# A change to a kernel

A Trainium2 kernel in Tile for eight cores. Each change is traced through the code before it is run; then its result is given, and at the end why.

## The inputs

From the reference program:

~~~python
D_MODEL = 1024
BATCH = 1
SEQ = 1024
DEPTH = 1
CHUNK = 64
D_MIX = D_MODEL
RET_WIDTH = D_MIX // 2
RET_HEADS = 4
RET_DK = RET_WIDTH // RET_HEADS
RET_DV = RET_WIDTH // RET_HEADS
ROPE_BASE = 10000.0
GLA_WIDTH = D_MIX - RET_WIDTH
GLA_HEADS = 4
GLA_KEY_WIDTH = GLA_WIDTH // 2
GLA_DK = GLA_KEY_WIDTH // GLA_HEADS
GLA_DV = GLA_WIDTH // GLA_HEADS
GLA_GATE_RANK = 16
GLA_GATE_TAU = 16.0
D_FF = 4 * D_MODEL
LN_EPS = 1e-5
DEEPNORM_ALPHA = (2.0 * DEPTH) ** 0.25
DEEPNORM_BETA = (8.0 * DEPTH) ** -0.25
IN_SPLITS = (RET_WIDTH, RET_WIDTH, RET_WIDTH, RET_WIDTH,
             GLA_KEY_WIDTH, GLA_KEY_WIDTH, GLA_WIDTH, GLA_WIDTH, GLA_GATE_RANK)
D_IN_PROJ = sum(IN_SPLITS)
VALUE_SLOTS = (2, 6)
kernel_name = 'hybrid_retention_gla_deepnorm_adaln'
_first_inputs = setup_float32
_narrow_inputs = setup_float32
~~~

The reference program's inputs, by name, type and shape, before any split over the cores:

~~~text
x: bfloat16 [1, 1024, 1024]
c: bfloat16 [1, 1024]
w_ada: bfloat16 [1, 1024, 6144]
b_ada: bfloat16 [1, 6144]
w_in: bfloat16 [1, 1024, 3600]
ret_norm_w: bfloat16 [1, 512]
gla_gate_w: bfloat16 [1, 16, 256]
gla_gate_b: bfloat16 [1, 256]
gla_norm_w: bfloat16 [1, 512]
w_out: bfloat16 [1, 1024, 1024]
ln1_w: bfloat16 [1, 1024]
ln1_b: bfloat16 [1, 1024]
w_ff1: bfloat16 [1, 1024, 4096]
w_ff2: bfloat16 [1, 4096, 1024]
ln2_w: bfloat16 [1, 1024]
ln2_b: bfloat16 [1, 1024]
~~~

## The kernel

This version passes the check below. Parts that the changes do not touch are left out, as marked.

~~~python
import collections
import functools
import math
import numpy as np
import ml_dtypes
import concourse.bass as bass
import concourse.tile as tile
from concourse import mybir
from concourse.libnrt import (
    PhysicalAddress,
    get_dma_mask_from_physical,
    logical_to_physical_core_id,
)
BF = mybir.dt.bfloat16
F32 = mybir.dt.float32
U16 = mybir.dt.uint16
ACTF = mybir.ActivationFunctionType
ALU = mybir.AluOpType
POOL = mybir.EngineType.Pool
NCORES = 8
ALPHA = 2.0 ** 0.25
EPS = 1e-5
CLAMP = 85.0 * 16.0
def input_shard_spec():
    tok = ("core_a", "core_b")
    return {
        "x": (None, tok, None),
        "w_ff1": (None, None, "hbm"),
# ... lines 29 to 37 left out
def _phys(node, logical):
    return logical_to_physical_core_id(logical, node, trn_type="TRN2")
@functools.cache
def _engines(node, base, src, dsts):
    ps = _phys(node, base + src)
    legal = []
    for d in dsts:
        m = get_dma_mask_from_physical(ps, _phys(node, base + d))
        legal.append([e for e in range(16) if m >> e & 1])
    taken = [[] for _ in dsts]
    free = set(range(16))
    far = [i for i in range(len(dsts)) if len(legal[i]) < 16]
    near = [i for i in range(len(dsts)) if len(legal[i]) == 16]
    for group in (far, near):
        pool = [e for e in range(16) if e in free and all(e in legal[i] for i in group)]
        for n, i in enumerate(group):
            k = len(pool) // len(group)
            taken[i] = pool[n * k : n * k + k]
            free -= set(taken[i])
    return tuple(sum(1 << e for e in t) for t in taken)
def _tables():
    f = np.float32
# ... lines 60 to 64 left out
    same = (s_ // 64) == (t_ // 64)
    before = (s_ // 64) < (t_ // 64)
# ... lines 67 to 85 left out
            tab[r, :, 23 + 2 * s] = 1 - blocks[s]
            ang = (g * 256 + blocks[s] * 128 + t)[:, None].astype(f) * inv[None, :].astype(f)
            rope[:, s, 0] = np.cos(ang)
            rope[:, s, 1] = np.sin(ang)
        tab[r, :, 288:416] = rope.reshape(128, 256).view(f)
    seg = (s_ // 32) == (t_ // 32)
    lower = seg & (s_ <= t_)
    upper = seg & (s_ > t_)
    m1 = (lower | ((same | before) & ~seg)).astype(np.uint16)
    m2 = upper.astype(np.uint16)
    ident = np.eye(128, dtype=bf).view(np.uint16)
    return tab, np.concatenate([ident, m1, m2], 1)
def kernel(tc, ins, outs):
    nc = tc.nc
    out = outs[0]
    PE, ACT, DVE, GP, SP = nc.tensor, nc.scalar, nc.vector, nc.gpsimd, nc.sync
    tab_np, con_np = _tables()
    tab_d = nc.inline_tensor(tab_np, name="rank_tab")
    con_d = nc.inline_tensor(con_np, name="const_tab")
    pid = nc.sync.partition_id()
    hh = pid % 2
    oh = 1 - hh
    gg = pid // 2
    x, c, w_ada, b_ada, w_in = ins["x"], ins["c"], ins["w_ada"], ins["b_ada"], ins["w_in"]
    w_out, w_ff1, w_ff2 = ins["w_out"], ins["w_ff1"], ins["w_ff2"]
    from contextlib import ExitStack
    with ExitStack() as st:
        cp = st.enter_context(tc.tile_pool(name="const", bufs=1))
        wk = st.enter_context(tc.tile_pool(name="work", bufs=2))
        sm = st.enter_context(tc.tile_pool(name="small", bufs=4))
        pacc = st.enter_context(tc.tile_pool(name="pacc", bufs=4, space=bass.MemoryType.PSUM))
        ptr = st.enter_context(tc.tile_pool(name="ptr", bufs=2, space=bass.MemoryType.PSUM))
        po = st.enter_context(tc.tile_pool(name="po", bufs=1, space=bass.MemoryType.PSUM))
        def T(shape, dt, name):
            return cp.tile(shape, dt, name=name)
        ovl = st.enter_context(tc.tile_pool(name="ovl", bufs=1))
        def V(shape, dt, name, off):
            return ovl.tile(shape, dt, name=name, offset=off * 1024)
        modA = T([128, 8, 2], F32, "modA")
        modB = T([128, 8, 4], F32, "modB")
        urec = T([128, 3, 386], BF, "urec")
        mixR = T([128, 4, 128], BF, "mixR")
        hF = [[T([128, 16, 128], BF, f"hF{b}{i}") for i in range(2)] for b in range(2)]
        u2R = T([128, 8, 128], BF, "u2R")
        x1o = T([128, 4, 256], F32, "x1o")
        stR = [T([128, 18], F32, f"stR{e}") for e in range(4)]
        og = [T([128, 2, 1024], BF, f"og{e}") for e in range(4)]
        shared = [modA, modB, urec, mixR, u2R, x1o, *hF[0], *hF[1], *stR, *og]
        cc = st.enter_context(
            tc.collective(
                replica_groups=[list(range(8))],
                shared_outs=[t[:] for t in shared],
                sems=19,
            )
        )
        S_MODA, S_MODB, S_ST, S_MIX, S_U2, S_X1, S_H00, S_H01, S_H10, S_H11, S_DONE, *S_Z = cc.sems
        S_S, S_O = S_Z[:4], S_Z[4:]
        def arms():
            for arm in tc.SwitchCoreId([POOL], n=512):
                rank = arm.logical % 8
                yield arm.node_id_4, arm.logical - rank, rank
        def send(node, base, rank, sem, items, done=None):
            masks = _engines(node & 1, base, rank, tuple(d for d, _, _ in items))
            tr = []
            for (d, src, dst), m in zip(items, masks):
                pa = PhysicalAddress.from_phys(_phys(node & 1, base + d))
                tr.append(
                    bass.RemoteDMATransfer(
                        dma_engine_mask=m,
                        srcs=[src],
                        dsts=[bass.Dst(dst, rid=pa.rid, pnc=pa.pnc, write_sem=sem.sem)],
                    )
                )
            cc.remote_dma_fused(tr, local_sem=done)
            return [bin(m).count("1") for m in masks]
        def exchange(sem, inc, acquire, plan):
            for node, base, rank in arms():
                send(node, base, rank, sem, plan(rank))
            if inc:
                cc.wait_inc(sem, inc, acquire=acquire)
        E_ = mybir.EngineType
        st.enter_context(tc.manual_schedule(engines={E_.PE, E_.SP, E_.Pool, E_.DVE, E_.Activation}))
        NOP = 64
        ACT.preload_act_table_set("natural_log_exp_and_others")
        c_sb = T([128, 8], BF, "c_sb")
        ACT.dma_start(c_sb[:], c[0, :].rearrange("(p k) -> p k", p=128))
        con = T([128, 384], U16, "con")
        ACT.dma_start(con[:], con_d[:, :])
        x_sb = V([128, 2, 1024], BF, "x_sb", 40)
        for b, off in enumerate((oh, hh)):
            SP.dma_start(x_sb[:, b, :], x[0, bass.ds(off * 128, 128), :])
        warm = T([128, 512], BF, "warm")
        GP.memset(warm[:], 0.0)
        epst = T([128, 1], F32, "epst")
        GP.memset(epst[:], EPS)
        sgl = T([128, 2, 2, 128], BF, "sgl")
        GP.memset(sgl[:], 0.0)
        urx = T([128, 3, 256], BF, "urx")
        GP.memset(urx[:], 0.0)
        us = T([128, 386], BF, "us")
        uf = T([128, 2, 512], BF, "uf")
        GP.memset(uf[:, :, 256:512], 0.0)
        wA = V([128, 8, 256], BF, "wA", 0)
        ada = w_ada[0].rearrange("(p k) n -> p k n", p=128)
        for k in range(0, 8, 4):
            SP.dma_start(wA[:, k : k + 4, :], ada[:, k : k + 4, bass.ds(pid * 256, 256)])
        ident = con[:, 0:128].bitcast(BF)
        gmask = con[:, 128:384].rearrange("p (m t) -> p m t", m=2)
        bA = T([128, 2], BF, "bA")
        SP.dma_start(bA[:], b_ada[0, bass.ds(pid * 256, 256)].rearrange("(t p) -> p t", p=128), allow_slow_non_contiguous=True)
        wi = w_in[0].rearrange("(k p) n -> p k n", p=128)
        def load(dst, src, n, step):
            for k in range(0, n, step):
                SP.dma_start(dst[:, k : k + step], src(k, k + step))
        w_glr = T([128, 240], BF, "w_glr")
        GP.memset(w_glr[:, 128:240], 0.0)
        GP.dma_start(w_glr[:, 0:128].rearrange("p (k n) -> p k n", k=8), wi[:, :, 3584:3600])
        w_gqk = [V([128, 8, 128], BF, f"w_gqk{j}", 4 - 4 * j) for j in range(2)]
        load(w_gqk[0], lambda a, b: wi[:, a:b, bass.ds(hh * 128 + 2048, 128)], 8, 4)
        gate_w = T([16, 128], BF, "gate_w")
        GP.dma_start(gate_w[:], ins["gla_gate_w"][0])
        gate_b = T([128, 1], BF, "gate_b")
        GP.dma_start(gate_b[:], ins["gla_gate_b"][0, :].rearrange("(p o) -> p o", o=1))
        load(w_gqk[1], lambda a, b: wi[:, a:b, bass.ds(hh * 128 + 2304, 128)], 8, 2)
        w_rqk = V([128, 8, 2, 256], BF, "w_rqk", 16)
        w_v = V([128, 8, 2, 256], BF, "w_v", 8)
        w_g = V([128, 8, 2, 256], BF, "w_g", 24)
        for j in range(2):
            load(w_rqk[:, :, j, :], lambda a, b: wi[:, a:b, bass.ds(hh * 256 + 512 * j, 256)], 8, 4)
        tab = T([128, 416], F32, "tab")
        SP.dma_start(tab[:], tab_d[bass.ds(pid, 1)].rearrange("o p n -> p (o n)"))
        rmask = tab[:, 32:288].rearrange("p (j t) -> p j t", j=2)
        rope = tab[:, 288:416].bitcast(BF).rearrange("p (b s c) -> p b s c", b=2, s=2)
        for j in range(2):
            load(w_v[:, :, j, :], lambda a, b: wi[:, a:b, bass.ds(hh * 256 + (1024 + 1536 * j), 256)], 8, 4)
        for j in range(2):
            load(w_g[:, :, j, :], lambda a, b: wi[:, a:b, bass.ds(hh * 256 + (1536 + 1536 * j), 256)], 8, 4)
        wB = V([128, 8, 512], BF, "wB", 32)
        load(wB, lambda a, b: ada[:, a:b, bass.ds(pid * 512 + 2048, 512)], 8, 1)
        bB = T([128, 4], BF, "bB")
        SP.dma_start(bB[:], b_ada[0, bass.ds(pid * 512 + 2048, 512)].rearrange("(t p) -> p t", p=128), allow_slow_non_contiguous=True)
        wn = T([128, 512], BF, "wn")
        for i, nm in enumerate(("ret_norm_w", "gla_norm_w")):
            SP.dma_start(wn[:, 256 * i : 256 * i + 256], ins[nm][0:1, :].broadcast_to([128, 256]))
        SP.nop(cycle_cnt=1400)
        wo = V([128, 8, 1024], BF, "wo", 55)
        wov = w_out[0].rearrange("(a h b p) n -> p a h b n", a=2, h=2, b=2, p=128)
        for ri, rv in ((1, oh), (0, hh)):
            for a in range(2):
                for b in range(2):
                    for ci in range(2):
                        SP.dma_start(
                            wo[:, 4 * ri + 2 * a + b, 512 * ci : 512 * ci + 512],
                            wov[:, a, bass.ds(rv, 1), b, 512 * ci : 512 * ci + 512].rearrange("p o n -> p (o n)"),
# ... lines 240 to 242 left out
        for ci in range(2):
            cs_ = slice(512 * ci, 512 * ci + 512)
            SP.dma_start(l1w[:, cs_], ins["ln1_w"][0:1, cs_].broadcast_to([128, 512]))
            SP.dma_start(l1b[:, cs_], ins["ln1_b"][0:1, cs_].broadcast_to([128, 512]))
        wf1 = T([128, 8, 2048], BF, "wf1")
        f1v = w_ff1[0].rearrange("(k p) n -> p k n", p=128)
        for q in range(4):
            for k in range(8):
                SP.dma_start(wf1[:, k, 512 * q : 512 * q + 512], f1v[:, k, 512 * q : 512 * q + 512])
                SP.nop(cycle_cnt=NOP)
        LO, HI = slice(0, 64), slice(64, 128)
        l2h = V([128, 2, 256], BF, "l2h", 58)
        for i, nm in enumerate(("ln2_w", "ln2_b")):
            for c, pr in enumerate((LO, HI)):
                SP.dma_start(l2h[pr, i, :], ins[nm][0:1, 256 * c : 256 * c + 256].broadcast_to([64, 256]))
        def dummy(n):
            ps = pacc.tile([128, 512], F32, name="acc")
            for _ in range(n):
                PE.matmul(ps[:], lhsT=warm[:, 0:128], rhs=warm[:, 0:512], start=True, stop=True)
        def rsqrt(dst, var, scale=1.0, bias=None):
            l_ = sm.tile(list(dst.shape), F32, name="rs_l")
            ACT.activation(l_[:], var, ACTF.Ln, scale=scale, bias=0.0 if bias is None else bias)
            ACT.activation(dst, l_[:], ACTF.Exp, scale=-0.5)
        dummy(8)
        cs = T([128, 8], BF, "cs")
        ce = sm.tile([128, 8], F32, name="ce")
# ... lines 269 to 273 left out
        def ada_mm(w, n):
            ps = pacc.tile([128, 512], F32, name="acc")
            for j in range(n):
                for k in range(8):
                    PE.matmul(ps[:, j : j + 1], lhsT=w[:, k, 128 * j : 128 * j + 128], rhs=cs[:, k : k + 1], start=k == 0, stop=k == 7)
            return ps
        xn = V([128, 2, 1024], BF, "xn", 44)
        D1 = 1.0 / 1024.0
        def sq(dst, src):
            jk = wk.tile([128, 1024], BF, name="xh")
            ACT.activation(jk[:, 0 : src.shape[-1]], src, ACTF.Square, scale=1.0 / 32.0, accum_out=dst)
        def rstd(m, q0, q1, nm):
            nv = sm.tile([128, 1], F32, name="nv" + nm)
            DVE.scalar_tensor_tensor(nv[:], m, m, q0, ALU.mult, ALU.subtract)
            rs = sm.tile([128, 1], F32, name="rs" + nm)
            rsqrt(rs[:], nv[:], scale=-1.0, bias=q1)
            return rs
        def norm_x(b, m, rs):
            DVE.tensor_scalar(xn[:, b, :], x_sb[:, b, :], m[:, 0:1], rs[:], ALU.subtract, ALU.mult)
        s6 = sm.tile([128, 12], F32, name="s6")
        for i in range(2):
            DVE.bn_stats(s6[:, 6 * i : 6 * i + 6], x_sb[:, 0, 512 * i : 512 * i + 512])
        mvx = sm.tile([128, 2], F32, name="mv")
        DVE.bn_aggr(mvx[:], s6[:])
        sx1 = sm.tile([128, 2], F32, name="sx1")
        sq(sx1[:, 1:2], x_sb[:, 1, :])
        jk = wk.tile([128, 1024], BF, name="xh")
        DVE.tensor_scalar(jk[:], x_sb[:, 1, :], D1, None, ALU.mult, ALU.add, accum_out=sx1[:, 0:1])
        rsx = sm.tile([128, 1], F32, name="rs")
        rsqrt(rsx[:], mvx[:, 1:2], bias=epst[:])
# ... lines 304 to 306 left out
        ps = ada_mm(wA, 2)
        norm_x(0, mvx, rsx)
        DVE.tensor_tensor(mA[:], ps[:, 0:2], bA[:], ALU.add)
        exchange(S_MODA, 16, [modA[:]], lambda r: [(d, mA[:], modA[:, r, :]) for d in range(8)])
        norm_x(1, mx1, rsx1)
        pts = [ptr.tile([128, 4, 256], BF, name="tr") for _ in range(2)]
# ... lines 313 to 319 left out
        mAf = modA[:].rearrange("p r t -> p (r t)")
        DVE.tensor_scalar(sc1[:], mAf[:, 8:16], 1.0, None, ALU.add)
        uT = V([128, 8, 256], BF, "uT", 48)
        KO = (0, 4, 1, 5, 2, 6, 3, 7)
        for kt in KO:
            if kt < 4:
                DVE.tensor_scalar(uT[:, kt, :], pts[kt // 4][:, kt % 4, :], sc1[:, kt : kt + 1], mAf[:, kt : kt + 1], ALU.mult, ALU.add)
            else:
                ACT.activation(uT[:, kt, :], pts[kt // 4][:, kt % 4, :], ACTF.Identity, bias=mAf[:, kt : kt + 1], scale=sc1[:, kt : kt + 1])
        ps = pacc.tile([128, 512], F32, name="acc")
        gqk_ps = pacc.tile([128, 512], F32, name="acc")
# ... lines 331 to 337 left out
        zp = pacc.tile([128, 512], F32, name="acc")
# ... lines 339 to 342 left out
        zm = T([128, 256], F32, "zm")
        DVE.tensor_scalar(zm[:], zp[:, 0:256], gbf[:], 0.0, ALU.add, ALU.min)
        za = T([128, 256], F32, "za")
        ACT.activation(za[:], zp[:, 0:256], ACTF.Abs, bias=gbf[:])
        ACT.activation(za[:], za[:], ACTF.Exp, scale=-1.0)
        ACT.activation(za[:], za[:], ACTF.Ln, bias=1.0)
        gqk = T([128, 2, 256], BF, "gqk")
        ACT.activation(gqk[:].rearrange("p a b -> p (a b)"), gqk_ps[:], ACTF.Copy)
        gq, gk = gqk[:, 0, :], gqk[:, 1, :]
        bb = T([128, 2, 128], F32, "bb")
        for b in range(2):
            DVE.tensor_tensor_scan(bb[:, b, :], zm[:, 128 * b : 128 * b + 128], za[:, 128 * b : 128 * b + 128], 0.0, ALU.add, ALU.subtract)
        I16 = 1.0 / 16.0
        bend = T([128, 2], F32, "bend")
# ... lines 357 to 361 left out
        for i in range(2):
            DVE.tensor_scalar(ea[:, 2 * i : 2 * i + 2], tab[:, 22 + 2 * i : 24 + 2 * i], bend[:, 1 - i : 2 - i], None, ALU.mult)
        DVE.tensor_tensor(ea[:, 4:5], bend[:, 0:1], bend[:, 1:2], ALU.add)
        dec = T([128, 5], F32, "dec")
        ACT.activation(dec[:], ea[:], ACTF.Exp)
# ... lines 367 to 370 left out
        b8 = bb[:].rearrange("p b (c s) -> p (b c) s", c=4)
        DVE.tensor_tensor(dd[:, 2, :].rearrange("p (b t) -> p b t", b=8), b8, b8[:, :, 15:16].broadcast_to([128, 8, 32]), ALU.subtract)
        DVE.tensor_scalar(dd[:, 2, :], dd[:, 2, :], CLAMP, -CLAMP, ALU.min, ALU.max)
        DVE.tensor_tensor(dd[:, 0, :].rearrange("p (b t) -> p b t", b=2), bb[:], bb[:, :, 63:64].broadcast_to([128, 2, 128]), ALU.subtract)
        DVE.tensor_tensor(dd[:, 1, :].rearrange("p (b t) -> p b t", b=4), b4, b4[:, :, 31:32].broadcast_to([128, 4, 64]), ALU.subtract)
        ks = T([128, 4, 128], BF, "ks")
        DVE.tensor_tensor(ks[:, 0:2, :], gk.rearrange("p (b t) -> p b t", b=2), es[:], ALU.mult)
# ... lines 378 to 386 left out
        for b in range(2):
            ps = pacc.tile([128, 512], F32, name="acc")
            for j in range(2):
                for k in range(8):
                    PE.matmul(ps[:, 256 * j : 256 * j + 256], lhsT=uT[:, k, 128 * b : 128 * b + 128], rhs=w_rqk[:, k, j, :], start=k == 0, stop=k == 7)
            ACT.activation(rqs[:, b, :], ps[:], ACTF.Copy)
            if b == 0:
                ACT.activation(ep[:], dd[:, 2, :], ACTF.Exp, scale=I16)
                ACT.activation(em[:], dd[:, 2, :], ACTF.Exp, scale=-I16)
            else:
                ACT.activation(dd[:, 0:2, :], dd[:, 0:2, :], ACTF.Abs)
                ACT.activation(el[:], dd[:, 0:2, :], ACTF.Exp, scale=-I16)
            X = rqs[:, b, :].rearrange("p (j s c) -> p j s c", j=4, s=2)
            cosb = rope[:, b, 0, :].unsqueeze(1).broadcast_to([128, 8, 64])
            sinb = rope[:, b, 1, :].unsqueeze(1).broadcast_to([128, 4, 64])
            ra = wk.tile([128, 512], BF, name="ra")
            DVE.tensor_tensor(ra[:].rearrange("p (j c) -> p j c", j=8), rqs[:, b, :].rearrange("p (j c) -> p j c", j=8), cosb, ALU.mult)
            rb = wk.tile([128, 4, 2, 64], BF, name="rb")
# ... lines 405 to 416 left out
        def prod(t_, a, e):
            DVE.tensor_tensor(t_, a, e, ALU.mult)
        def prod_tile(name):
            return T([128, 256], BF, name)
# ... lines 421 to 431 left out
        def kd_own(b):
            for j in range(2):
                GP.tensor_scalar(kd[:, b, 0, j, :], qk[:, b, 256 + 128 * j : 384 + 128 * j], tab[:, j : j + 1], None, ALU.mult)
        def v_mm(b):
            ps = pacc.tile([128, 512], F32, name="acc")
            for j in range(2):
                for k in range(8):
                    PE.matmul(ps[:, 256 * j : 256 * j + 256], lhsT=uT[:, k, 128 * b : 128 * b + 128], rhs=w_v[:, k, j, :], start=k == 0, stop=k == 7)
            return ps
        def v_evac(b, ps):
            s2 = sm.tile([128, 2], F32, name="vsum")
            for j in range(2):
                ACT.activation(v[:, b, 128 * j : 128 * j + 128], ps[:, 128 * j : 128 * j + 128], ACTF.Copy, accum_out=s2[:, j : j + 1])
            ACT.activation(v[:, b, 256:512], ps[:, 256:512], ACTF.Copy)
            DVE.tensor_scalar(s2[:], s2[:], 1.0 / 128.0, None, ALU.mult)
            for j in range(2):
                o_ = v[:, b, 128 * j : 128 * j + 128]
                DVE.tensor_scalar(o_, o_, s2[:, j : j + 1], None, ALU.subtract)
        def qk_tr(b):
            pt = ptr.tile([128, 4, 256], BF, name="tr")
            for j in range(4):
                PE.transpose(pt[:, j, 0:128], qk[:, b, 128 * j : 128 * j + 128], ident)
            return pt
        def qk_evac(b, pt):
            ACT.activation(qkT[:, b], pt[:, :, 0:128], ACTF.Copy)
        def gla_scores():
            ps = [po.tile([128, 512], F32, name=f"o{j}") for j in range(2)]
# ... lines 459 to 477 left out
        def gla_mask(j, ps):
            for m in range(2):
                DVE.copy_predicated(sgl[:, j], gmask[:, m, :].unsqueeze(1).broadcast_to([128, 2, 128]), ps[:, 256 * m : 256 * m + 256].rearrange("p (b t) -> p b t", b=2))
        ps = v_mm(0)
        pt = ptr.tile([128, 4, 256], BF, name="tr")
# ... lines 483 to 488 left out
        qd = V([128, 2, 3, 2, 128], BF, "qd", 16)
        def decay_q(eng, b, i):
            for j in range(2):
                sc = tab[:, 10 + 6 * b + 2 * i + j : 11 + 6 * b + 2 * i + j]
                if eng is ACT:
                    ACT.activation(qd[:, b, i, j, :], qkT[:, b, j, :], ACTF.Copy, scale=sc)
                else:
                    eng.tensor_scalar(qd[:, b, i, j, :], qkT[:, b, j, :], sc, None, ALU.mult)
        decay_q(ACT, 0, 0)
        kd_own(0)
        ps = v_mm(1)
# ... lines 500 to 502 left out
        def gates_mm(b, ps, js=(0, 1)):
            for j in js:
                for k in range(8):
                    PE.matmul(ps[:, 256 * j : 256 * j + 256], lhsT=uT[:, k, 128 * b : 128 * b + 128], rhs=w_g[:, k, j, :], start=k == 0, stop=k == 7)
        def gates_clamp(b, ps):
            DVE.tensor_scalar(gcs[:, b, :], ps[:], -60.0, None, ALU.max)
        def gates_act(b):
            ge = wk.tile([128, 512], F32, name="y")
            return (
                lambda: ACT.activation(ge[:], gcs[:, b, :], ACTF.Exp, scale=-1.0),
                lambda: ACT.activation(ge[:], ge[:], ACTF.Ln, bias=1.0),
                lambda: ACT.activation(sg[:, b, :], ge[:], ACTF.Exp, scale=-1.0),
            )
        def gates_w(b):
            gw = wk.tile([128, 512], BF, name="mx")
            GP.tensor_tensor(gw[:], gcs[:, b, :], wn[:], ALU.mult)
            return gw
# ... lines 520 to 523 left out
        ur = pacc.tile([128, 512], F32, name="acc")
        ug = pacc.tile([128, 512], F32, name="acc")
        g_ps0 = pacc.tile([128, 512], F32, name="acc")
# ... lines 527 to 540 left out
        def st_plan(r):
            g, h = r // 2, r % 2
            return [(2 * ((g + d) % 4) + h, us[:] if g + d < 4 else warm[:, 0:386], urec[:, d - 1, :]) for d in (1, 2, 3)]
# ... lines 544 to 547 left out
        def ptr_f32():
            return ptr.tile([128, 4, 256], BF, name="tr")[:].rearrange("p a t -> p (a t)").bitcast(F32)
        ua = [pacc.tile([128, 512], F32, name="acc") for _ in range(2)]
        def uf_evac(b):
            fl = tab[:, 22 + 2 * (1 - b) : 23 + 2 * (1 - b)]
            ACT.activation(uf[:, 1 - b, 0:256], ua[b][:, 0:256], ACTF.Copy, scale=fl)
            for j in range(2):
                pr, gs = slice(64 * j, 64 * j + 64), slice(256 + 128 * j, 384 + 128 * j)
                ACT.activation(uf[pr, 1 - b, gs], ua[b][pr, gs], ACTF.Copy, scale=fl[pr])
        for b in (1, 0):
            for j in range(2):
                cs_ = slice(128 * j, 128 * j + 128)
                PE.matmul(ua[b][:, cs_], lhsT=kd[:, b, 0, j, :], rhs=v[:, b, cs_], start=True, stop=True)
            PE.matmul(ua[b][:, 256:512], lhsT=kst[:, b, :], rhs=v[:, b, 256:512], start=True, stop=True)
        ps = ptr_f32()
# ... lines 563 to 573 left out
        g_ps1 = pacc.tile([128, 512], F32, name="acc")
        decay_q(GP, 1, 1)
        cc.wait_inc(S_ST, 16, acquire=[urec[:]])
        for j, eng in enumerate((GP, DVE)):
            pr = slice(64 * j, 64 * j + 64)
            eng.tensor_copy(urx[pr, :, 128 * j : 128 * j + 128], urec[pr, :, 256:384])
        decay_q(GP, 1, 2)
        dmr = T([128, 2], F32, "dmr")
# ... lines 582 to 588 left out
        o_ps = [po.tile([128, 512], F32, name=f"o{b}")[:].rearrange("p (i e) -> p i e", i=4) for b in range(2)]
        def outputs(b):
            o = o_ps[b]
            for j in range(2):
                cs_ = slice(128 * j, 128 * j + 128)
                PE.matmul(o[:, j, :], lhsT=sr[:, j, b, :], rhs=v[:, b, cs_], start=True, stop=False)
                PE.matmul(o[:, j, :], lhsT=qkT[:, b, j, :], rhs=uf[:, b, cs_], start=False, stop=False)
# ... lines 596 to 603 left out
        def gate_mul(b, gw):
            DVE.tensor_tensor(sg[:, b, :], sg[:, b, :], gw[:], ALU.mult)
        def norm_rs(ss):
            rs = sm.tile([128, 4], F32, name="hrs")
            rsqrt(rs[:], ss[:])
            return rs
        def norm_ss(b, n):
            ss = sm.tile([128, 4], F32, name="hss")
            s6 = sm.tile([128, 4, 6], F32, name="hs6")
            mv = sm.tile([128, 4, 2], F32, name="hmv")
            for i in range(n, 4):
                jk = wk.tile([128, 1024], BF, name="xh")
                ACT.activation(jk[:, 0:128], o_ps[b][:, i, :], ACTF.Square, scale=128.0**-0.5, accum_out=ss[:, i : i + 1])
            for i in range(n):
                DVE.bn_stats(s6[:, i, :], o_ps[b][:, i, :])
            for i in range(n):
                DVE.bn_aggr(mv[:, i, :], s6[:, i, :])
            DVE.tensor_tensor(ss[:, 0:n], mv[:, 0:n, 0], mv[:, 0:n, 0], ALU.mult)
            ve = sm.tile([128, 4], F32, name="hve")
            DVE.tensor_tensor(ve[:, 0:n], mv[:, 0:n, 1], tab[:, 6 : 6 + n], ALU.add)
            if n < 4:
                DVE.tensor_tensor(ss[:, n:4], ss[:, n:4], tab[:, 6 + n : 10], ALU.add)
            DVE.tensor_tensor(ss[:, 0:n], ss[:, 0:n], ve[:, 0:n], ALU.add)
            return ss
        def norm_apply(b, rs):
            o = o_ps[b]
            mx = wk.tile([128, 512], BF, name="mx")
            for i in range(4):
                cs_ = slice(128 * i, 128 * i + 128)
                DVE.scalar_tensor_tensor(mx[:, cs_], o[:, i, :], rs[:, i : i + 1], sg[:, b, cs_], ALU.mult, ALU.mult)
            return mx
        def mix_tr(b, mx):
            pt = [ptr.tile([128, 4, 256], BF, name="tr") for _ in range(2)]
            for i in range(4):
                PE.transpose(pt[i // 2][:, i % 2, 0:128], mx[:, 128 * i : 128 * i + 128], ident)
            ACT.activation(mixO[b][:, 0:2], pt[0][:, 0:2, 0:128], ACTF.Copy)
            if b == 0:
                ACT.activation(mixO[b][:, 2:4], pt[1][:, 0:2, 0:128], ACTF.Copy)
                for node, base, rank in arms():
                    send(node, base, rank, S_MIX, [(rank ^ 1, mixO[0][:], mixR[:])])
            else:
                DVE.tensor_copy(mixO[b][:, 2:4], pt[1][:, 0:2, 0:128])
        gbc = V([128, 3, 512], BF, "gbc", 52)
        def gate_rows(q):
            ps = pacc.tile([128, 512], F32, name="acc")
            for i in range(4):
                col = (0, 4, 24)[q] + i
                PE.matmul(ps[:, 128 * i : 128 * i + 128], lhsT=gb[:, col : col + 1].broadcast_to([128, 128]), rhs=ident, start=True, stop=True)
            return lambda: ACT.activation(gbc[:, q, :], ps[:], ACTF.Copy)
        outputs(0)
        gates_mm(1, g_ps1)
# ... lines 655 to 667 left out
        def mb_slot(r, d):
            return r if r < 6 else 6 + ((r % 2) ^ (d % 2))
        mxp0 = norm_apply(0, rs0)
        DVE.tensor_tensor(mB[:], mb_ps[:, 0:4], bB[:], ALU.add)
        exchange(S_MODB, 0, None, lambda r: [(d, mB[:], modB[:, mb_slot(r, d), :]) for d in range(8)])
        ss1 = norm_ss(1, 2)
        act1[2]()
        mix_tr(0, mxp0)
        rs1 = norm_rs(ss1)
        dummy(5)
        cc.wait_inc(S_MODB, 16, acquire=[modB[:]])
        mBf = modB[:].rearrange("p r t -> p (r t)")
        sc2_ = T([128, 8], F32, "sc2")
        gb = T([128, 32], BF, "gb")
        GP.tensor_copy(gb[:], mBf)
        GP.tensor_scalar(sc2_[:], mBf[:, 16:24], 1.0, None, ALU.add)
        gate_mul(1, gw1)
        mxp1 = norm_apply(1, rs1)
        cc.wait_inc(S_MIX, 16, acquire=[mixR[:]])
        x1 = V([128, 1024], F32, "x1", 32)
        u2T = V([128, 8, 128], BF, "u2T", 48)
        z = V([128, 2, 512], F32, "z", 36)
        sz = sm.tile([128, 6], F32, name="sz")
        sx = sm.tile([128, 6], F32, name="sx")
        xh = wk.tile([128, 1024], BF, name="xh")
        C = [slice(0, 512), slice(512, 1024)]
        def wout(i):
            w = P[i].stop - P[i].start
            for kk in range(8):
                lh = mixR[:, kk - 4, :] if kk > 3 else mixO[1][:, kk, :]
                PE.matmul(pw[i][:, 0:w], lhsT=lh, rhs=wo[:, kk, P[i]], start=kk == 0, stop=kk == 7)
        P = [slice(0, 384), slice(384, 768), slice(768, 1024)]
# ... lines 700 to 703 left out
        gate_rows(2)()
        g2h = V([128, 256], BF, "g2h", 59)
        l1s = sm.tile([128, 1], F32, name="l1s")
        jk = wk.tile([128, 1024], BF, name="xh")
        ACT.activation(jk[:], l1b[:], ACTF.Copy, accum_out=l1s[:])
        zf = z[:].rearrange("p a n -> p (a n)")
        pw = [pacc.tile([128, 512], F32, name="acc") for _ in range(3)]
        gf = gbc[:].rearrange("p q n -> p (q n)")
        for i in range(3):
            wout(i)
            y = wk.tile([128, 512], F32, name="y")
            w = P[i].stop - P[i].start
            DVE.tensor_tensor(y[:, 0:w], pw[i][:, 0:w], gf[:, P[i]], ALU.mult)
            DVE.scalar_tensor_tensor(zf[:, P[i]], x_sb[:, 1, P[i]], ALPHA, y[:, 0:w], ALU.mult, ALU.add, accum_out=sz[:, i : i + 1])
            sq(sz[:, 3 + i : 4 + i], zf[:, P[i]])
        dummy(22)
        m = sm.tile([128, 1], F32, name="ma")
        q = sm.tile([128, 1], F32, name="qa")
        st_ = sm.tile([128, 2], F32, name="st")
        DVE.scalar_tensor_tensor(m[:], sz[:, 0:1], sz[:, 1:2], sz[:, 2:3], ALU.add, ALU.add)
        DVE.tensor_scalar(m[:], m[:], D1, None, ALU.mult)
        for ci in range(2):
            DVE.scalar_tensor_tensor(zf[:, C[ci]], zf[:, C[ci]], m[:], l1w[:, C[ci]], ALU.subtract, ALU.mult, accum_out=st_[:, ci : ci + 1])
            if ci == 0:
                DVE.tensor_scalar(q[:], sz[:, 3:4], sz[:, 4:5], EPS, ALU.add, ALU.add)
                rs = rstd(m[:], q[:], sz[:, 5:6], "a")
        Q = [slice(0, 512), slice(512, 896), slice(896, 1024)]
        m2 = sm.tile([128, 1], F32, name="mb")
        nvb = sm.tile([128, 1], F32, name="nvb")
        for i in range(3):
            DVE.scalar_tensor_tensor(x1[:, Q[i]], zf[:, Q[i]], rs[:], l1b[:, Q[i]], ALU.mult, ALU.add)
            sq(sx[:, i : i + 1], x1[:, Q[i]])
            if i == 0:
                DVE.scalar_tensor_tensor(m2[:], st_[:, 0:1], st_[:, 1:2], rs[:], ALU.add, ALU.mult)
            elif i == 1:
                DVE.tensor_scalar(m2[:], m2[:], l1s[:], D1, ALU.add, ALU.mult)
        q = sm.tile([128, 1], F32, name="qb")
        DVE.scalar_tensor_tensor(nvb[:], m2[:], m2[:], epst[:], ALU.mult, ALU.subtract)
        DVE.scalar_tensor_tensor(q[:], sx[:, 0:1], sx[:, 1:2], nvb[:], ALU.add, ALU.subtract)
        for ci in range(2):
            DVE.tensor_scalar(xh[:, C[ci]], x1[:, C[ci]], m2[:], None, ALU.subtract)
        rs2 = sm.tile([128, 1], F32, name="rsb")
        rsqrt(rs2[:], q[:], bias=sx[:, 2:3])
        dg = T([128, 128], BF, "dg")
        DVE.tensor_scalar(dg[:], ident, rs2[:], None, ALU.mult)
        for kk in range(2):
            pt = ptr.tile([128, 4, 256], BF, name="tr")[:].rearrange("p a t -> p (a t)").bitcast(F32).rearrange("p (a t) -> p a t", a=4)
# ... lines 751 to 753 left out
            for k in range(4):
                kt = 4 * kk + k
                if kk == 0:
                    DVE.tensor_scalar(u2T[:, kt, :], pt[:, k, :], sc2_[:, kt : kt + 1], mBf[:, 8 + kt : 9 + kt], ALU.mult, ALU.add)
                else:
                    ACT.activation(u2T[:, kt, :], pt[:, k, :], ACTF.Identity, bias=mBf[:, 8 + kt : 9 + kt], scale=sc2_[:, kt : kt + 1])
        for c, pr in enumerate((LO, HI)):
            ACT.activation(g2h[pr], gbc[pr, 2, 256 * c : 256 * c + 256], ACTF.Copy)
        exchange(S_U2, 0, None, lambda r: [(r ^ 1, u2T[:], u2R[:])])
        def x1_rows(r):
            return [
                (d, x1[TH[e], 512 * (d % 2) + 256 * c : 512 * (d % 2) + 256 * c + 256], x1o[TH[c], 2 * (r % 2) + e, :])
                for d in (r, r ^ 1)
                for e in range(2)
                for c in range(2)
            ]
        TH = (LO, HI)
        exchange(S_X1, 0, None, x1_rows)
        cc.wait_inc(S_U2, 16, acquire=[u2R[:]])
        wf2 = [V([128, 16, 512], BF, f"wf2{i}", 16 * i) for i in range(2)]
        f2v = w_ff2[0].rearrange("(h k p) n -> p h k n", h=2, p=128)
        for i in range(2):
            for k in range(16):
                SP.dma_start(wf2[i][:, k, :], f2v[:, i, k])
                SP.nop(cycle_cnt=(3 + i) * NOP)
        S_H = ((S_H00, S_H01), (S_H10, S_H11))
        def ff1_k(ps, u, q, i, k):
            PE.matmul(
                ps[:, 128 * i : 128 * i + 128],
                lhsT=wf1[:, k, 512 * q + 128 * i : 512 * q + 128 * i + 128],
                rhs=u[:, k, :],
                start=k == KO[0],
                stop=k == KO[-1],
            )
        def ff1_mm(u, q, ps=None):
            i0 = 0 if ps is None else 1
            ps = pacc.tile([128, 512], F32, name="acc") if ps is None else ps
            for i in range(i0, 4):
                for k in KO:
                    ff1_k(ps, u, q, i, k)
            return ps
        def h_wait(b, i):
            cc.wait_inc(S_H[b][i], 32, acquire=[hF[b][i][:]])
        def ff1_out(own, q, ps):
            rl = wk.tile([128, 512], BF, name="rl")
            ACT.activation(rl[:], ps[:], ACTF.Relu)
            hs = wk.tile([128, 4, 128], BF, name="hs")
            DVE.tensor_tensor(hs[:].rearrange("p a t -> p (a t)"), rl[:], rl[:], ALU.mult)
            for node, base, rank in arms():
                b, i = (rank if own else rank ^ 1) % 2, rank % 2
                send(node, base, rank, S_H[b][i], [(d, hs[:], hF[b][i][:, 4 * q : 4 * q + 4, :]) for d in (rank, rank ^ 1)])
        f = [pacc.tile([128, 512], F32, name="acc") for _ in range(3)]
        for k in KO:
            for q in range(3):
                ff1_k(f[q], u2T, q, 0, k)
        for q in range(4):
            ff1_out(True, q, ff1_mm(u2T, q, f[q] if q < 3 else None))
        cc.wait_inc(S_X1, 16, acquire=[x1o[:]])
        h_wait(0, 0)
        h_wait(1, 1)
        for q in range(4):
            ff1_out(False, q, ff1_mm(u2R, q))
        h_wait(0, 1)
        h_wait(1, 0)
        pid_a = ACT.partition_id()
        def arrived(sem, dst, to):
            for node, base, rank in arms():
                if rank == 0:
                    tot = sum(bin(m).count("1") for r in range(8) for m in _engines(node & 1, base, r, to))
                    cc.wait_inc(sem, tot, acquire=[dst[:]])
                else:
                    GP.nop()
        sent = collections.Counter()
        def tail_send(sem, plan):
            for node, base, rank in arms():
                n = send(node, base, rank, sem, plan(rank), S_DONE)
                sent[node, base, rank] += sum(n)
        sh = [T([128, 24], F32, f"sh{e}") for e in range(4)]
        zh = [None] * 4
        oh_ = [T([128, 256], BF, f"oh{e}") for e in range(4)]
        oh = out[0].rearrange("(gb ga b p) n -> b ga p gb n", gb=2, ga=2, b=2)
        seen = T([128, 2, 1], BF, "seen")
        def ff2_mm(e, ps, ks, first, last):
            b, hf = e // 2, e % 2
            for k in ks:
                for c, pr in enumerate((LO, HI)):
                    PE.matmul(
                        ps[pr, 0:256],
                        lhsT=hF[b][k // 16][:, k % 16, 64 * hf : 64 * hf + 64],
                        rhs=wf2[k // 16][:, k % 16, 256 * c : 256 * c + 256],
                        start=k == first,
                        stop=k == last,
                    )
        def ff2_piece(e, ps):
            y = wk.tile([128, 512], F32, name="y")
            zh[e] = wk.tile([128, 256], F32, name="zh")
            DVE.tensor_tensor(y[:, 0:256], ps[:, 0:256], g2h[:], ALU.mult)
            DVE.scalar_tensor_tensor(zh[e][:], x1o[:, e, :], ALPHA, y[:, 0:256], ALU.mult, ALU.add)
            DVE.bn_stats(sh[e][:, 0:6], zh[e][:])
            st_, a = stR[e], sh[e]
            tail_send(
                S_S[e],
                lambda r: [
                    (r ^ 1, a[:, 0:6], st_[:, 0:6]),
                    (r, a[LO, 0:6], st_[HI, 6:12]),
                    (r, a[HI, 0:6], st_[LO, 6:12]),
                    (r ^ 1, a[LO, 0:6], st_[HI, 12:18]),
                    (r ^ 1, a[HI, 0:6], st_[LO, 12:18]),
                ],
            )
        def out_piece(e):
            b, hf = e // 2, e % 2
            cc.wait_inc(S_S[e], 15, acquire=[stR[e][:]])
            DVE.tensor_copy(sh[e][:, 6:24], stR[e][:])
            mv = sm.tile([128, 2], F32, name="mv")
            DVE.bn_aggr(mv[:], sh[e][:])
            rs = sm.tile([128, 1], F32, name="rs")
            rsqrt(rs[:], mv[:, 1:2], bias=epst[:])
            DVE.scalar_tensor_tensor(zh[e][:], zh[e][:], mv[:, 0:1], l2h[:, 0, :], ALU.subtract, ALU.mult)
            DVE.scalar_tensor_tensor(oh_[e][:], zh[e][:], rs[:, 0:1], l2h[:, 1, :], ALU.mult, ALU.add)
            def rows(r):
                dst = og[e][64 * (r // 2 % 2) : 64 * (r // 2 % 2) + 64, r // 4]
                return [(0, oh_[e][pr], dst[:, 512 * (r % 2) + 256 * c : 512 * (r % 2) + 256 * c + 256]) for c, pr in enumerate((LO, HI))]
            tail_send(S_O[e], rows)
            arrived(S_O[e], og[e], (0, 0))
            for ga, pr in enumerate((LO, HI)):
                eng, p_ = ((SP, pid), (ACT, pid_a))[ga if e == 3 else 0]
                eng.dma_start(oh[b, ga, 64 * hf : 64 * hf + 64], og[e][pr], cond=p_ == 0)
        DVE.tensor_copy(seen[:], l2h[:, :, 0:1])
        ps = [pacc.tile([128, 512], F32, name="acc") for _ in range(2)]
        ff2_mm(0, ps[0], range(16), 0, 31)
        ff2_mm(1, ps[1], range(8), 0, 31)
        ff2_mm(0, ps[0], range(16, 27), 0, 31)
        ff2_mm(1, ps[1], range(8, 11), 0, 31)
        ff2_mm(0, ps[0], range(27, 32), 0, 31)
        ff2_piece(0, ps[0])
        ff2_mm(1, ps[1], range(11, 32), 0, 31)
        out_piece(0)
        ff2_piece(1, ps[1])
        out_piece(1)
        for e in range(2, 4):
            ps = pacc.tile([128, 512], F32, name="acc")
            ff2_mm(e, ps, (*range(16, 32), *range(16)), 16, 15)
            ff2_piece(e, ps)
            out_piece(e)
        for node, base, rank in arms():
            cc.wait_inc(S_DONE, sent[node, base, rank], block_collective=True)
~~~

## The check

Each version is built for the chip and then run in the instruction-level simulator with its race detector on. The run must end, and the outputs must be finite and agree with the reference within bounds. A version can fail by a data race, a semaphore race, a deadlock, NaN or inf, wrong values, a read of memory that it has not written, or a refusal by the build. The simulator fills memory that was never written with NaN and refuses most reads of bytes that still belong to an earlier tile. Tile gives a tile its slot at its first write; tiles of one tag take their slots in the order in which the code first writes them, while other ready work may be reordered; a deadlock over slots is found when the kernel is built.

## Change 1, to the kernel above

~~~diff
--- before.py
+++ after.py
@@ -128,18 +128,18 @@
         hF = [[T([128, 16, 128], BF, f"hF{b}{i}") for i in range(2)] for b in range(2)]
         u2R = T([128, 8, 128], BF, "u2R")
         x1o = T([128, 4, 256], F32, "x1o")
-        stR = [T([128, 18], F32, f"stR{e}") for e in range(4)]
-        og = [T([128, 2, 1024], BF, f"og{e}") for e in range(4)]
+        stR = [T([128, 18 if e < 3 else 42], F32, f"stR{e}") for e in range(5)]
+        og = [T([128, 2 if e < 3 else 1, 1024], BF, f"og{e}") for e in range(5)]
         shared = [modA, modB, urec, mixR, u2R, x1o, *hF[0], *hF[1], *stR, *og]
         cc = st.enter_context(
             tc.collective(
                 replica_groups=[list(range(8))],
                 shared_outs=[t[:] for t in shared],
-                sems=19,
+                sems=21,
             )
         )
         S_MODA, S_MODB, S_ST, S_MIX, S_U2, S_X1, S_H00, S_H01, S_H10, S_H11, S_DONE, *S_Z = cc.sems
-        S_S, S_O = S_Z[:4], S_Z[4:]
+        S_S, S_O = S_Z[:5], S_Z[5:]
         def arms():
             for arm in tc.SwitchCoreId([POOL], n=512):
                 rank = arm.logical % 8
@@ -815,7 +815,6 @@
             ff1_out(False, q, ff1_mm(u2R, q))
         h_wait(0, 1)
         h_wait(1, 0)
-        pid_a = ACT.partition_id()
         def arrived(sem, dst, to):
             for node, base, rank in arms():
                 if rank == 0:
@@ -828,58 +827,79 @@
             for node, base, rank in arms():
                 n = send(node, base, rank, sem, plan(rank), S_DONE)
                 sent[node, base, rank] += sum(n)
-        sh = [T([128, 24], F32, f"sh{e}") for e in range(4)]
-        zh = [None] * 4
-        oh_ = [T([128, 256], BF, f"oh{e}") for e in range(4)]
+        TK = (64, 64, 64, 32, 32)
+        T0 = (0, 64, 0, 64, 96)
+        sh = [T([128, 12 * 128 // TK[e]], F32, f"sh{e}") for e in range(5)]
+        zh = [None] * 5
+        oh_ = [T([128, 4 * TK[e]], BF, f"oh{e}") for e in range(5)]
         oh = out[0].rearrange("(gb ga b p) n -> b ga p gb n", gb=2, ga=2, b=2)
+        oq = out[0].rearrange("(g b p) n -> b g p n", g=4, b=2)
+        x1q = V([128, 2, 128], F32, "x1q", 56)
+        g2q = V([128, 128], BF, "g2q", 57)
+        l2q = V([128, 2, 128], BF, "l2q", 60)
         seen = T([128, 2, 1], BF, "seen")
+        def groups(e):
+            t, w = TK[e], 4 * TK[e]
+            return [(j, slice(t * j, t * j + t), slice(w * j, w * j + w)) for j in range(128 // t)]
         def ff2_mm(e, ps, ks, first, last):
-            b, hf = e // 2, e % 2
+            b, t = int(e > 1), slice(T0[e], T0[e] + TK[e])
             for k in ks:
-                for c, pr in enumerate((LO, HI)):
+                for _, pr, cols in groups(e):
                     PE.matmul(
-                        ps[pr, 0:256],
-                        lhsT=hF[b][k // 16][:, k % 16, 64 * hf : 64 * hf + 64],
-                        rhs=wf2[k // 16][:, k % 16, 256 * c : 256 * c + 256],
+                        ps[pr, 0 : 4 * TK[e]],
+                        lhsT=hF[b][k // 16][:, k % 16, t],
+                        rhs=wf2[k // 16][:, k % 16, cols],
                         start=k == first,
                         stop=k == last,
                     )
         def ff2_piece(e, ps):
+            w, n = 4 * TK[e], 128 // TK[e]
             y = wk.tile([128, 512], F32, name="y")
-            zh[e] = wk.tile([128, 256], F32, name="zh")
-            DVE.tensor_tensor(y[:, 0:256], ps[:, 0:256], g2h[:], ALU.mult)
-            DVE.scalar_tensor_tensor(zh[e][:], x1o[:, e, :], ALPHA, y[:, 0:256], ALU.mult, ALU.add)
-            DVE.bn_stats(sh[e][:, 0:6], zh[e][:])
-            st_, a = stR[e], sh[e]
-            tail_send(
-                S_S[e],
-                lambda r: [
-                    (r ^ 1, a[:, 0:6], st_[:, 0:6]),
-                    (r, a[LO, 0:6], st_[HI, 6:12]),
-                    (r, a[HI, 0:6], st_[LO, 6:12]),
-                    (r ^ 1, a[LO, 0:6], st_[HI, 12:18]),
-                    (r ^ 1, a[HI, 0:6], st_[LO, 12:18]),
-                ],
-            )
+            zh[e] = wk.tile([128, 256], F32, name=f"zh{e % 2}")
+            g2, xx = (g2h, x1o[:, e, :]) if e < 3 else (g2q, x1q[:, e - 3, :])
+            DVE.tensor_tensor(y[:, 0:w], ps[:, 0:w], g2[:], ALU.mult)
+            DVE.scalar_tensor_tensor(zh[e][:, 0:w], xx, ALPHA, y[:, 0:w], ALU.mult, ALU.add)
+            DVE.bn_stats(sh[e][:, 0:6], zh[e][:, 0:w])
+            st_, a, t = stR[e], sh[e], TK[e]
+            def plan(r):
+                items = [(r ^ 1, a[:, 0:6], st_[:, 0:6])]
+                for i, d in enumerate((r, r ^ 1)):
+                    for m in range(1, n):
+                        o = 6 * (i * (n - 1) + m)
+                        items.append((d, a[0 : 128 - t * m, 0:6], st_[t * m : 128, o : o + 6]))
+                        items.append((d, a[128 - t * m : 128, 0:6], st_[0 : t * m, o : o + 6]))
+                return items
+            tail_send(S_S[e], plan)
         def out_piece(e):
-            b, hf = e // 2, e % 2
-            cc.wait_inc(S_S[e], 15, acquire=[stR[e][:]])
-            DVE.tensor_copy(sh[e][:, 6:24], stR[e][:])
+            b, w, t = int(e > 1), 4 * TK[e], TK[e]
+            cc.wait_inc(S_S[e], 15 if e < 3 else 13, acquire=[stR[e][:]])
+            DVE.tensor_copy(sh[e][:, 6:], stR[e][:])
             mv = sm.tile([128, 2], F32, name="mv")
             DVE.bn_aggr(mv[:], sh[e][:])
             rs = sm.tile([128, 1], F32, name="rs")
             rsqrt(rs[:], mv[:, 1:2], bias=epst[:])
-            DVE.scalar_tensor_tensor(zh[e][:], zh[e][:], mv[:, 0:1], l2h[:, 0, :], ALU.subtract, ALU.mult)
-            DVE.scalar_tensor_tensor(oh_[e][:], zh[e][:], rs[:, 0:1], l2h[:, 1, :], ALU.mult, ALU.add)
+            l2 = l2h if e < 3 else l2q
+            DVE.scalar_tensor_tensor(zh[e][:, 0:w], zh[e][:, 0:w], mv[:, 0:1], l2[:, 0, :], ALU.subtract, ALU.mult)
+            DVE.scalar_tensor_tensor(oh_[e][:], zh[e][:, 0:w], rs[:, 0:1], l2[:, 1, :], ALU.mult, ALU.add)
             def rows(r):
-                dst = og[e][64 * (r // 2 % 2) : 64 * (r // 2 % 2) + 64, r // 4]
-                return [(0, oh_[e][pr], dst[:, 512 * (r % 2) + 256 * c : 512 * (r % 2) + 256 * c + 256]) for c, pr in enumerate((LO, HI))]
+                g, n = r // 2, 128 // t
+                o = 512 * (r % 2)
+                dst = og[e][t * (g % n) : t * (g % n) + t, g // n]
+                return [(0, oh_[e][pr], dst[:, o + c.start : o + c.stop]) for _, pr, c in groups(e)]
             tail_send(S_O[e], rows)
-            arrived(S_O[e], og[e], (0, 0))
-            for ga, pr in enumerate((LO, HI)):
-                eng, p_ = ((SP, pid), (ACT, pid_a))[ga if e == 3 else 0]
-                eng.dma_start(oh[b, ga, 64 * hf : 64 * hf + 64], og[e][pr], cond=p_ == 0)
+            arrived(S_O[e], og[e], (0,) * (128 // t))
+            if t == 64:
+                for ga, pr in enumerate((LO, HI)):
+                    SP.dma_start(oh[b, ga, T0[e] : T0[e] + 64], og[e][pr], cond=pid == 0)
+            else:
+                SP.dma_start(oq[b, :, T0[e] : T0[e] + 32], og[e][:].rearrange("(g p) o n -> g p (o n)", g=4), cond=pid == 0)
         DVE.tensor_copy(seen[:], l2h[:, :, 0:1])
+        for j in range(4):
+            pr, c = slice(32 * j, 32 * j + 32), slice(128 * (j % 2), 128 * (j % 2) + 128)
+            ACT.activation(g2q[pr], g2h[pr, c], ACTF.Copy)
+            ACT.activation(l2q[pr], l2h[pr, :, c], ACTF.Copy)
+            for q in range(2):
+                SP.dma_start(x1q[pr, q, :], x1o[64 * (j // 2) + 32 * q : 64 * (j // 2) + 32 * q + 32, 3, c])
         ps = [pacc.tile([128, 512], F32, name="acc") for _ in range(2)]
         ff2_mm(0, ps[0], range(16), 0, 31)
         ff2_mm(1, ps[1], range(8), 0, 31)
@@ -891,10 +911,12 @@
         out_piece(0)
         ff2_piece(1, ps[1])
         out_piece(1)
-        for e in range(2, 4):
+        for e in range(2, 5):
             ps = pacc.tile([128, 512], F32, name="acc")
             ff2_mm(e, ps, (*range(16, 32), *range(16)), 16, 15)
             ff2_piece(e, ps)
-            out_piece(e)
+            if e > 2:
+                out_piece(e - 1)
+        out_piece(4)
         for node, base, rank in arms():
             cc.wait_inc(S_DONE, sent[node, base, rank], block_collective=True)
~~~

### Trace

1. Hunks in the diff's order.
 - Shared tiles: `stR` becomes five tiles (18, 18, 18, 42, 42 F32). `og` becomes five tiles (three `[128,2,1024]`, two `[128,1,1024]`).
 - `sems=21`; `S_S` and `S_O` are five each.
 - `pid_a` is removed.
 - `TK`, `T0`; `sh` and `oh_` resized; view `oq` and tiles `x1q`, `g2q`, `l2q` added.
 - `ff2_mm` goes by column groups of 64 or 32 partitions.
 - `ff2_piece`: tags `zh0`/`zh1`, rotated statistics sends.
 - `out_piece`: waits 15 or 13, `l2q`, four sends, new output DMA.
 - Preparation loop: ACT copies and eight SP DMAs.
 - Main loop: pieces 2, 3, 4, with `out_piece` one piece late.

2. Semaphores: eleven names stand before `*S_Z`, so 21 − 11 = 10; `S_Z[:5]` and `S_Z[5:]` give five each. Space grows by 288 B (`stR`), 288 B (`sh`) and 2 KiB (two `zh` tags of two 1 KiB slots). `og` stays 16 KiB and `oh_` stays 2 KiB. The total cannot be formed with lines left out.

3. Do the new overlays cover live bytes? `wo` is 8·1024·2 = 16 KiB at 55..71. `x1q` is 1 KiB at 56..57, `g2q` 256 B at 57, `l2h` 58..59, `g2h` 59..59.5, `l2q` 512 B at 60. `gbc` ends at 55 and `wf2` ends at 32. The new tiles therefore overlap only `wo`, whose last reader is `wout`, well before their first writes. Whether `l1w` or `l1b` sits there is in left-out lines.

4. Who writes `x1q`, `g2q`, `l2q`, and with which columns?
 - `x1_rows` puts token half e of rank r, column half c, in `x1o[TH[c], 2*(r%2)+e]`. Slot 3 is thus block 1, tokens 64..127.
 - For j=0, q=0 the copy reads partitions 0..31, columns 0..127. For j=1, q=1 it reads 32..63, columns 128..255. For j=3, q=1 it reads 96..127, columns 128..255, which are columns 384..511 of the core's half.
 - Group j needs columns 128j, and j//2 with j%2 gives exactly that; q selects tokens 64..95 or 96..127.
 - `g2q` and `l2q` use the same j split of `g2h` and `l2h`, so they match. All four groups are filled before piece 3.
 - The SP DMAs follow `cc.wait_inc(S_X1, 16, acquire=[x1o[:]])` in the code, and Tile tracks the dependency.

5. `ff2_mm` for e=3: `lhsT=hF[1][k//16][:, k%16, 64:96]` is `[128,32]`, rhs is `[128,128]`, output is `ps[32j:32j+32, 0:128]`. For e=4 the tokens are 96:128. Could the `start` of one group clear another's bits? The Trainium skill's PSUM page says `first_mm` clears one bank over the quadrants written, and each group is its own quadrant. The same page lets different column tiles write one bank together, and all four groups use all rows. Output starts 0/32/64/96 are legal column tiles. k runs 16..31 then 0..15, with `start` at 16 and `stop` at 15.

6. Statistics for n=4: the first item fills columns 0..5. For d=r, m=1,2,3 gives o = 6, 12, 18; for d=r^1, o = 24, 30, 36, ending at 42. For m=3, `a[0:32]` goes to `st_[96:128]` and `a[32:128]` to `st_[0:96]`, a complete rotation. Every partition receives seven records besides its own, so `sh` holds 48 columns, eight records of 128 elements. For n=2 the offsets are 0, 6, 12, as before.

7. Does the wait of 13 match? With n=2, five items share 16 engines: 16//5 = 3. A core receives two items from itself and three from its peer, 15, which agrees with the passing constant if both destinations allow all 16. With 13 items, 16//13 = 1. Arrivals are six from itself and 1+6 = 7 from the peer: 13. Every increment is required, so the wait cannot pass early.

8. `arrived` with `(0,)*4`: its total uses the same `_engines` call as the sends to rank 0. Could k be zero? The eight-way `S_MODA` exchange already serves four far destinations from one common pool, so that pool has at least four engines; four items get at least one each. `sent` adds the counts actually used for `S_DONE`.

9. Order and slots: pieces 2, 3, 4 run as piece(2), piece(3), out(2), piece(4), out(3), out(4) on every core. Each statistics send precedes the wait of its own piece. Rank 0 blocks in `arrived(S_O[2])` before sending piece 4's statistics, but other cores' piece 2 outputs need only piece 2 statistics, so no cycle forms. `zh0` holds pieces 0, 2, 4: the third tile reuses piece 0's slot, whose `out_piece(0)` is earlier in the code. `zh1` holds 1 and 3. `acc` has four banks and at most two of these are needed at once.

10. Outputs: for e=3, g = r//2 places rank r at rows 32g of `og[3]`, columns 512(r%2)+128j. Eight ranks fill 128×1024. The DRAM row is 256g+128b+p in `oq`, with p in 64..95 or 96..127, the same token order as `oh` with g = 2·gb+ga.

11. The riskiest access is `og[e][:].rearrange("(g p) o n -> g p (o n)", g=4)` as a DMA source. Its written form has g stepping 32 partitions and p stepping one partition in a non-leading dimension. The Trainium skill's DMA page warns that such a form builds, runs and mis-addresses on the chip. Here the split is in natural order: steps 32 rows × 4 and 1 row × 32 join exactly into 1 row × 128, unlike the page's permuted `p k f`. Flat addressing or joined dimensions read the right bytes; an unjoined, chip-like reading would run past the 2 KiB row. The printed lines do not show which lowering is used, so this remains the residual risk.

12. Remaining: all output DMAs are on SP with `pid`, which was read on SP, so dropping `pid_a` leaves no reader. Widths `0:w` match `g2q`, `l2q[:, i, :]` and `oh_` at 128. `sh[e][:, 6:]` is 42 wide, matching `stR`; its write is disjoint from the columns 0..5 being sent.

13. Weighing: counts, columns, slots and overlays close. Forecast: the version should pass. The riskiest new access is the split-partition output DMA, closed only by its dimensions joining to one partition step; if that fails, a read outside the tile is the likeliest alternative.

Verdict before the run: it passes the check (chance of passing: 73 in 100).

### Result

The version read memory that it had not written, or went out of bounds.

~~~text
concourse.bass_interp.WorkerFailure: Worker process crashed during simulation: 1 (exit code 1)
Worker 1 raised ValueError: og3_135: access pattern [[32768, 4], [1, 32768]] at element offset 0, with 2-byte elements, spans bytes [0, 65536) of each partition, counted from the tensor's first byte there, but the tensor's bytes there are [0, 2048). On trn2 a run past the end does not wrap into the next partition: it lands on whatever is allocated after the tensor in the same one. Keep the access inside the tensor, or allocate one tensor that covers the whole range
~~~

## Trying a fix

Step 11 named this access. In `og3_135`, `[32768, 4]` is `g` stepping 32 rows of 1024 elements, and `[1, 32768]` is `p` joined to the row: 65536 bytes against 2048. One DMA per group keeps partitions in dimension 0; `og[4]` takes the same line.

~~~diff
--- before.py
+++ after.py
@@ -893,5 +893,6 @@
                     SP.dma_start(oh[b, ga, T0[e] : T0[e] + 64], og[e][pr], cond=pid == 0)
             else:
-                SP.dma_start(oq[b, :, T0[e] : T0[e] + 32], og[e][:].rearrange("(g p) o n -> g p (o n)", g=4), cond=pid == 0)
+                for g in range(4):
+                    SP.dma_start(oq[b, g, T0[e] : T0[e] + 32], og[e][32 * g : 32 * g + 32, 0], cond=pid == 0)
         DVE.tensor_copy(seen[:], l2h[:, :, 0:1])
         for j in range(4):
~~~

Each source is now `[32, 1024]` with a one-row partition step and 2048 bytes per partition, and each destination is 32 rows of 1024. The four groups cover all rows of `og[3]` and `og[4]` once. No space, remote count or semaphore of the collective changes. Six more SP transfers are added after `arrived`. The remaining risk is a race or a wrong value that the crash hid; the recounted 13 arrivals and column splits make that unlikely. Chance of passing: 85 in 100.

The patched version passed the check.

The run confirms that four DMAs, each with a `[32, 1024]` source, pass for `og[3]` and `og[4]`, and that no second fault was hidden; it did not test the loop on each piece alone, and the patched version was not run on a chip. The patch cures the fault. It gives up the single output transfer of pieces 3 and 4; the five pieces stay. The code shows no other place to mend.

## Why change 1 failed

The rule that decides is in the message and on the Trainium skill's DMA page: on the SBUF side only dim 0 selects partitions, and every later step runs along one partition's row. Before the change the output DMAs read `og[e][pr]`, a plain slice with its partitions in dim 0.

A chip would be harmed: by that page such a run does not wrap into the next partition but reads whatever is allocated after the tensor, so wrong output rows would follow.

The trace in hindsight. Step 11 went wrong. It quoted the right operand and the right warning, and even said that an unjoined reading "would run past the 2 KiB row". Yet it favoured the reading in which the steps "join exactly into 1 row × 128", and left the other as a residual risk.

That join of g with p was assumed. The code keeps g and p as separate dimensions. What merges is p with the columns, since 32 rows of 1024 elements are contiguous in flat indexing; step 11 did not try that merge. With or without it, dim 0 steps 32 rows and the rest runs on inside one partition. The page's rule covers any non-leading dimension that steps whole partitions, not only the permuted `p k f`.

Step 13 repeated the error by resting the access on that joining, though it did name an access outside the tile as the likeliest failure. Step 10 checked only the DRAM rows and the placement in `og`, which hold.

Step 9 also has a false premise, though not one behind this failure: rank 0 does not block in `arrived(S_O[2])`. By default `cc.wait_inc` only declares the count and holds no engine; what waits is the later access to `og[2]`, here the output DMAs. Its finding of no cycle stands, and the patched version ran to the end.

To carry over. When a change gives a DMA an SBUF operand whose partition axis has been split by `rearrange`, write out its steps: any step of whole partitions outside dim 0 runs along one partition, so compare that span in bytes with the tile's row.
